# A change to a kernel

A Trainium2 kernel in raw Bass. Each change is traced through the code before it is run; then its result is given, and at the end why.

## The inputs

From the reference program:

~~~python
D_MODEL = 1024
BATCH = 1
SEQ = 512
DEPTH = 2
GRID_W = 64
N_MEM = 256
EPS = 1e-6
POOL_WIDTH = D_MODEL // 2
POOL_GROUPS = 4
POOL_GROUP_W = POOL_WIDTH // POOL_GROUPS
POOL_WINDOWS = (2, 4, 8, 16)
MLA_HEADS = 8
MLA_NOPE = 64
MLA_ROPE = 32
MLA_V = 64
MLA_QK = MLA_NOPE + MLA_ROPE
Q_LORA = D_MODEL // 4
KV_LORA = D_MODEL // 8
ROPE_THETA = 10000.0
Q_BLOCK = 128
W_IN_EVEN = POOL_WIDTH + Q_LORA + KV_LORA + MLA_ROPE
MIX_EVEN = POOL_WIDTH + MLA_HEADS * MLA_V
NA_HEADS = 16
NA_HEAD_DIM = 64
NA_KH = 8
NA_KW = 16
NA_WIDTH = NA_HEADS * NA_HEAD_DIM
MEM_HEADS = 4
MEM_HEAD_DIM = D_MODEL // MEM_HEADS
D_FF = 4 * D_MODEL
CTX_LEN = 256
N_RET_HEADS = 4
RET_HEAD_DIM = 128
N_GLA_HEADS = 4
GLA_KEY_DIM = 64
GLA_VAL_DIM = 128
GLA_GATE_RANK = 16
GLA_GATE_NORM = 16.0
D_FF_2 = 4 * D_MODEL
CHUNK = 64
ROPE_BASE = 10000.0
LN2 = 0.6931471805599453
RET_W = N_RET_HEADS * RET_HEAD_DIM
GLA_K = N_GLA_HEADS * GLA_KEY_DIM
GLA_V = N_GLA_HEADS * GLA_VAL_DIM
MIX_W = RET_W + GLA_V
def setup_inputs(seed=0):
    out = dict(first_inputs(seed))
    for name, value in second_inputs(seed + 1).items():
        if name != "x":
            out[name + "_2"] = value
    return out
def setup_inputs(seed=0):
    import zlib
    import numpy as np
    out = dict(_drawn_inputs(seed))
    spreads = {}
    factors = {'mix_norm_g': 4.163,
     'xattn_norm_g': 8.0,
     'mem_q_g': 8.0,
     'mem_tok_norm_g': 8.0,
     'mem_k_g': 8.0,
     'pool_scale': 4.696,
     'q_lora_g': 8.0,
     'kv_lora_g': 8.0,
     'mla_q_g': 8.0,
     'mla_k_g': 8.0,
     'na_q_g': 8.0,
     'na_k_g': 8.0,
     'na_rpb': 7.082,
     'ctx_2': 2.776,
     'norm1_g_2': 8.0,
     'gla_gate_b_2': 8.0,
     'gla_norm_g_2': 28.604,
     'norm2_g_2': 8.0,
     'final_g_2': 7.203}
    for name, (base, spread) in spreads.items():
        noise = np.random.default_rng([zlib.crc32(name.encode()), seed]).standard_normal(out[name].shape)
        drawn = base * np.exp(spread * noise) if base else spread * noise
        out[name] = jnp.asarray(drawn.astype(out[name].dtype))
    for name, factor in factors.items():
        out[name] = (out[name] * factor).astype(out[name].dtype)
    return out
~~~

## The kernel

This version passes the check below. Parts that the changes do not touch are left out, as marked.

~~~python
from contextlib import ExitStack
import concourse.bass as bass
import numpy as np
from concourse import mybir
F = mybir.dt.float32
R = mybir.dt.float32r
ALU = mybir.AluOpType
ACT = mybir.ActivationFunctionType
AX = mybir.AxisListType.X
EPS = 1e-6
S, C, D = 512, 256, 1024
NEG = -1.0e30
# ... lines 13 to 33 left out
        self.eng, self.ins = eng, ins
    def then_inc(self, *label):
        g = self.eng
        g.n += 1
        if self.ins is not None:
            self.ins.then_inc(g.sem, 1)
        g.name(label, g.sem, g.n)
class Transfer:
    def __init__(self, eng, ins):
        self.eng, self.ins = eng, ins
    def then_inc(self, sem, *label):
        g = self.eng
        g.sent[id(sem)] = g.sent.get(id(sem), 0) + 16
        if self.ins is not None:
            self.ins.then_inc(sem, 16)
        g.name(label, sem, g.sent[id(sem)])
# ... lines 50 to 58 left out
    def wait_ge(self, *label):
        if label and self.e is None:
            return
        sem, value = self.counts[label] if label else (self.sem, self.n)
        if self.seen.get(id(sem), 0) < value:
            self.seen[id(sem)] = value
            if self.e is not None:
                self.e.wait_ge(sem, value)
    def matmul(self, o, l, r, start, stop):
        return Issued(self, self.e and self.e.matmul(o, l, r, start=start, stop=stop, skip_group_check=True))
    def transpose(self, o, i, ident):
        return Issued(self, self.e and self.e.transpose(o, i, ident))
    def activation(self, o, i, f, **kw):
        return Issued(self, self.e and self.e.activation(o, i, f, **kw))
# ... lines 73 to 83 left out
    def tensor_copy(self, o, a):
        return Issued(self, self.e and self.e.tensor_copy(o, a))
# ... lines 86 to 93 left out
    def dma_start(self, dst, src):
        return Transfer(self, self.e and self.e.dma_start(dst, src))
# ... lines 96 to 99 left out
        self.bank, self.ps, self.t0, self.n, self.opens = bank, ps, t0, n, opens
# ... lines 101 to 103 left out
        self.m, self.c0, self.views = m, c0, views
# ... lines 105 to 107 left out
        self.pairs, self.tiles = [], []
# ... lines 109 to 114 left out
def program(nc, A, out):
# ... lines 116 to 118 left out
    s_pe, s_act, s_dve, s_sp, s_pool = sem("pe_done"), sem("act_done"), sem("dve_done"), sem("sp_done"), sem("pool_done")
# ... lines 120 to 128 left out
    s_ctx = sem("ctx_landed")
    s_ret = [sem("ret_rope_landed0"), sem("ret_rope_landed1")]
    s_drel = [sem("ret_distance_landed0"), sem("ret_distance_landed1")]
    s_up = [sem("gate_up_landed0"), sem("gate_up_landed1")]
# ... lines 133 to 141 left out
    def place(shape, dt=F, offset=None):
        names[0] += 1
        n = int(np.prod(shape[1:])) * 4
        if offset is None:
            offset, at[0] = at[0], at[0] + (n + 31) // 32 * 32
        assert offset + n <= end, (shape, offset, n, end)
        return nc.alloc_sbuf_tensor_at(f"t{names[0]}", shape, dt, offset=offset)
# ... lines 149 to 163 left out
    X = place([128, 8, S])
    YB = at[0]
    Y = place([128, 4096])
    CX = Y[:, 0:2048].rearrange("p (k t) -> p k t", k=8)
# ... lines 168 to 175 left out
    MOD = [place([128, 48, 2]) for _ in range(2)]
    GM = place([128, 4, 8])
# ... lines 178 to 180 left out
    RS = [place([128, S]) for _ in range(2)]
    TMP = [place([128, S]) for _ in range(2)]
    ST4 = [place([128, 4]) for _ in range(8)]
    EP = place([128, 1])
    DYN = at[0]
    HR2 = place([128, 2, 8, S + C], R, DYN)
    HR1 = place([128, 2, 8, S], R, DYN)
    D1 = DYN + 2 * 8 * (S + C) * 4
    D1S = DYN + 2 * 8 * S * 4
    P = [ctx.enter_context(nc.psum_tensor(f"ps{i}", [128, 512], F)) for i in range(8)]
    def cst(name, rows_=128, cols=None):
        o = COFF[name]
        w = dict(CSTS)[name] if cols is None else cols
        return CST[0:rows_, o:o + w]
# ... lines 195 to 201 left out
    def block(w, k0, kc, c0, n):
        blocks.append((rows(w)[:, k0:k0 + kc, c0:c0 + n], kc, n))
        return len(blocks) - 1
    def feat(i, ms, segs, c0s=None):
        u = Use(len(uses), i, blocks[i][1], blocks[i][2])
        uses.append(u)
        for x in range(0, len(ms), 2):
            base = 3 * setno[0]
            setno[0] ^= 1
            pair = []
            for y, m in enumerate(ms[x:x + 2]):
                views = []
                for (t0, n) in segs:
                    if n == 512:
                        views.append(View(base + y, P[base + y][:, :], t0, n, True))
                    else:
                        views.append(View(base + 2, P[base + 2][:, 256 * y:256 * y + 256], t0, n, y == 0))
                pair.append(Tile(m, 128 * (x + y) if c0s is None else c0s[x + y], views))
            u.pairs.append(pair)
            u.tiles += pair
        u.segs = segs
        return u
# ... lines 224 to 226 left out
        u.segs, n = segs, len(segs)
# ... lines 228 to 230 left out
        u.pairs = [[t] for t in u.tiles]
# ... lines 232 to 241 left out
    def cols(w, c0s):
        return [block(w, 0, 8, c0, 256) for c0 in c0s]
    def two(b):
        return [2 * b, 2 * b + 1]
    def by_stream(i, ms, segs):
        return [feat(i, ms, [s]) for s in segs]
# ... lines 248 to 257 stand in the diff
                up(j + 1)
            f2[j] = []
            for b in range(2):
                i, ms = block(w2, 4 * j, 4, 512 * b, 512), list(range(4 * b, 4 * b + 4))
                f2[j] += by_stream(i, ms, segs) if (j, b) == (7, 1) else [feat(i, ms, segs)]
        return f1, f2
    q4 = [0, 256, 512, 768]
    U = Tiles()
    bl = cols(A["w_mem_kv"], range(0, 2048, 256))
    U.kvk = [feat(bl[b], two(b), ctx_only) for b in range(4)]
    U.kvv = [toks(bl[4 + b], [4, 5]) for b in range(4)]
    U.mix_out, U.mq, U.mo, U.ff = {}, {}, {}, {}
    for l in range(2):
        if l == 0:
            bl = cols(A["w_in_e"][0], [672, 512, 0, 256])
# ... lines 273 to 276 left out
        else:
            bl = cols(A["w_qkv_o"][0], range(0, 3072, 256))
            U.na_qk = [feat(bl[b], two(b), lat) for b in range(8)]
            U.na_v = [toks(bl[8 + b], list(range(4))) for b in range(4)]
            w = A["w_out_o"][0]
        U.mix_out[l] = [feat(i, two(b), lat) for b, i in enumerate(cols(w, q4))]
        U.mq[l] = [feat(i, two(b), lat) for b, i in enumerate(cols(A["w_mem_q"][l], q4))]
        U.mo[l] = [feat(i, two(b), lat) for b, i in enumerate(cols(A["w_mem_o"][l], q4))]
        U.ff[l] = mlp(A["w_ff1"][l], A["w_ff2"][l], lat)
    U.rq, U.rk, U.rv, U.rg, U.gq, U.gk, U.kt, U.gv, U.gg, U.gd, U.out2r, U.out2, U.ff2 = ({} for _ in range(13))
# ... lines 287 to 293 stand in the diff
        U.kt[l] = toks(bl[5], list(range(6)))
        U.gq[l] = feat(bl[6], [0, 1], segs)
        U.gv[l] = [toks(bl[7 + b], list(range(6))) for b in range(2)]
        U.rq[l] = [feat(bl[9 + b], two(b), segs) for b in range(2)]
        U.rk[l] = [feat(bl[11 + b], two(b), both) for b in range(2)]
        U.rv[l] = [toks(bl[13 + b], list(range(6))) for b in range(2)]
        setno[0] = 0
        w = A["w_out_2"][l]
        U.out2r[l] = [single(block(w, 0, 4, 512 * b, 512), list(range(4 * b, 4 * b + 4)), segs) for b in range(2)]
        U.out2[l] = [feat(block(w, 4, 4, 0, 512), [0, 1, 2, 3], segs)] + by_stream(block(w, 4, 4, 512, 512), [4, 5, 6, 7], segs)
        U.ff2[l] = mlp(A["w_mlp1_2"][l], A["w_mlp2_2"][l], segs)
    mod_steps = [s for s in range(32) if s % 4 != 1 or s < 5 or s > 21][:24]
    def whole(u):
        return ("mm", u.n, u.tiles[-1].m)
# ... lines 308 to 317 left out
    ar = Area(D1)
# ... lines 319 to 323 left out
    ar = Area(D1S)
# ... lines 325 to 328 left out
    E0.R, E0.U, E0.U2 = [ar([128, S + 32]) for _ in range(4)], ar([128, S + 32]), ar([128, S + 32])
    E0.PW, E0.RQ, E0.RQS, E0.NRQ = ar([128, 4, 128]), ar([128, 64]), ar([128, 64]), ar([128, 64])
    ar = Area(pt, pt + 16384)
    E0.CQ, E0.CKV, E0.KR, E0.KSQ, E0.SN = ar([128, 2, S]), ar([128, S]), ar([128, S]), ar([128, S]), ar([128, S])
    E0.WKV = ar([128, 1024])
    ar = Area(HRbase := DYN, D1S)
# ... lines 335 to 339 left out
    ar = Area(D1S)
# ... lines 341 to 349 left out
    ar = Area(D1S)
# ... lines 351 to 354 left out
    def ff_area(T, with_ada):
        ar = Area(DYN + 2 * 8 * T * 4)
        f = Tiles()
        f.HID = [ar([128, 2, 4, T], R) for _ in range(2)]
        if with_ada:
            f.ADA = [ar([128, 2048]) for _ in range(2)]
            f.ACC = [ar([128, 2, 256]) for _ in range(2)]
        return f
# ... lines 363 to 369 stand in the diff
    H.Q, H.K, gqk = ar([128, 4, T]), ar([128, 4, T]), ar.at
    H.GQ, H.GK, H.MG = ar([128, 2, T]), ar([128, 2, T]), place([128, 4, T], F, gqk)
    H.RG = [place([128, S], F, ar.at + 2048 * i) for i in range(3)]
    H.KT = ar([128, 6, 256])
    H.GV, H.DT, H.UP, H.DEC = ar([128, 6, 512]), ar([33, T]), ar([33, 512]), ar([128, 2, 12])
    ar = Area(HRbase, D1)
    H.G, H.QD, H.KI = ar([128, 6, 256]), ar([128, 2, T]), ar([128, 2, T])
    H.KE, H.STT, H.O = ar([128, 6, 256]), ar([128, 2, 12, 128]), ar([128, 4, T])
    ar = Area(XB, YB)
    H.V, H.GT = ar([128, 6, 512]), [ar([128, S]) for _ in range(2)]
    ar = Area(YB, YB + 8192)
    H.DR, H.SC = ar([128, XR]), ar([128, S])
    H.RH = place([128, 2, 4, T], R, D1)
    ar = Area(YB + 8192, YB + 16384)
    H.CT, H.GS = ar([128, XR]), [ar([128, 256]) for _ in range(2)]
    ar = Area(D1)
# ... lines 386 to 436 left out
    def gla_banks(l):
        seq, work = [], gla_work(l)
# ... lines 439 to 467 left out
    def tensor(pe):
        free = {b: [] for b in range(8)}
        def opening(b):
            for label in free[b]:
                pe.wait_ge(*label)
# ... lines 473 to 476 left out
        def feature(u, x, ready_k, pairs=None):
            wv = weights(u)
            ss = [v.s for v in u.tiles[0].views]
# ... lines 480 to 510 left out
        def square_sum(key, bank, n, ks, buf, count=8):
            for k in ks:
                if k == 0:
                    opening(bank)
                pe.wait_ge("square", key, k)
                pe.matmul(P[bank][:, 0:n], cst("ones"), buf[k % 2][:, 0:n], k == 0, k == count - 1).then_inc(
                    "sumsq", key, k)
            free[bank] = [("rs", key)]
        def last_sums(key, segs):
            for s, n in segs:
                opening(6 + s)
                pe.wait_ge("added", (key, s), 5)
                pe.matmul(P[6 + s][:, 0:n], cst("ones"), RS[s][:, 0:n], True, False)
                for k in (6, 7):
# ... lines 525 to 532 stand in the diff
                feature(us[s + 1], x, ready_k, us[s + 1].pairs[1:2])
            last_sums(key, [(len(segs) - 1, segs[-1][1])])
        def head_sum(key, bank, ones_, n, rows_, bufs):
            opening(bank)
            for j, b in enumerate(bufs):
                pe.wait_ge("hsq", key, j)
                pe.matmul(P[bank][0:rows_, 0:n], ones_, SQ[b][0:rows_, 0:n], j == 0, j == len(bufs) - 1).then_inc(
                    "hss", key, j)
            free[bank] = [("rs", key)]
        def attention(key, nh, nk, scores, sc_ready, sbanks, tbanks, vw, vm, dst, sb, pt, prep):
# ... lines 543 to 556 left out
            for h in range(-1, nh + 1):
                for q in range(4):
# ... lines 559 to 568 left out
                    if h > 0 and q < vm:
                        g, m = h - 1, q
                        bk = 4 + (g + m) % 2
                        r0, r1, _ = dst(g, m)
# ... lines 573 to 584 left out
        def project_out(us, x, ready_k, key=None, segs=()):
# ... lines 586 to 591 left out
        def feed_forward(ff, tiles, x, ready_k, key, segs, l=None):
            f1, f2 = ff
# ... lines 594 to 661 left out
        free[7] = [("krt",)]
# ... lines 663 to 692 left out
        free[6] = [("rs", "mlar")]
# ... lines 694 to 821 left out
        def neighbour_values(h):
# ... lines 823 to 831 left out
            ins.then_inc("pv", "na", h)
            free[bk] = [("ol", "na", h)]
        for h in range(-1, 17):
# ... lines 835 to 839 left out
                if 0 <= h < 16 and q > 0:
                    neighbour_transposes(h, q - 1)
            if 0 <= h < 16:
# ... lines 843 to 857 stand in the diff
            for part in range(2):
                bk = 2 * (i % 2) + part
                opening(bk)
# ... lines 861 to 866 left out
    def hybrid_tensor(pe, l, feature, tokens, square_sum, opening, free, normed, project_out, feed_forward):
        nkey, segs, tasks = f"n1_{l}", segs_of(l), ret_tasks(l)
        x = normed(nkey)
        def turn(m):
            src = (H.Q if m < 4 else H.K)[:, m % 4, 0:S]
# ... lines 872 to 1050 left out
    def scalar(act):
        done = [-1]
        sq_free = {0: None, 1: None}
        rs_free = {0: None, 1: None}
# ... lines 1055 to 1064 left out
        def start(u):
            convert(u.i + 1)
        def square(j, src, n, rows_, label, *after):
# ... lines 1068 to 1072 left out
        def squares_of(key, bufs, src, n, ks, after):
            for k in ks:
                if bufs is SQ:
                    square(k % 2, src[:, k, :], n, 128, ("square", key, k), after(k))
                    sq_free[k % 2] = ("sumsq", key, k)
                else:
                    if k >= 2:
                        act.wait_ge("sumsq", key, k - 2)
                    act.wait_ge(*after(k))
                    act.activation(bufs[k % 2][:, 0:n], src[:, k, :], ACT.Square).then_inc("square", key, k)
        def square_of(key, s, src, n, k, after):
# ... lines 1084 to 1092 left out
            act.wait_ge(*after)
            act.activation(o[:, 0:n], src[:, k, :], ACT.Square).then_inc("square", (key, s), k)
# ... lines 1095 to 1098 left out
        def roots(items, inv_n):
            for (key, ps, rows_, r, label) in items:
                if rs_free[r] is not None:
                    act.wait_ge(*rs_free[r])
                act.wait_ge(*label)
                act.activation(RS[r][0:rows_, 0:ps.shape[-1]], ps, ACT.Ln, bias=EP[0:rows_, 0:1], scale=inv_n).then_inc(
                    "ln", key)
            for (key, ps, rows_, r, label) in items:
# ... lines 1107 to 1115 stand in the diff
                    j = k % 2
                    act.wait_ge("nv", key, k, s)
                    o, v = hr[:, 0, k, t0:t0 + n], TMP[j][:, 0:n]
                    if cols is not None:
                        act.activation(blocked(o), by_columns(v), ACT.Copy).then_inc("nhi", key, k, s)
                    elif sh is None:
# ... lines 1122 to 1127 stand in the diff
            for j, b in enumerate(bufs):
                square(b, srcs[j], n, 128, ("hsq", key, j), after[j])
                sq_free[b] = ("hss", key, j)
        def head_root(key, ps, r, inv_n, last, free):
            roots([(key, ps, 128, r, ("hss", key, last))], inv_n)
            rs_free[r] = free
        def scaled_root(key, ps, r, free):
            act.wait_ge(*rs_free[r])
            act.wait_ge("mean", key)
            act.activation(RS[r][:, :], ps, ACT.Ln).then_inc("ln", key)
            act.wait_ge("ln", key)
            act.activation(RS[r][:, :], RS[r][:, :], ACT.Exp, scale=-0.5).then_inc("guess", key)
            rs_free[r] = free
        def raise_tile(key, gain, k, after, cols=None):
# ... lines 1142 to 1151 left out
        def attention(key, nh, nk, sbanks, tbanks, scale, biased, vm, dst, out_hr, sb, pt, prep):
# ... lines 1153 to 1162 left out
            for h in range(-1, nh + 1):
                for q in range(4):
# ... lines 1165 to 1178 left out
                    if h > 0 and q < vm:
# ... lines 1180 to 1182 left out
                        act.activation(out_hr[r0:r1, 0, k, 0:S], P[4 + (g + m) % 2][r0:r1, :], ACT.Copy).then_inc(
# ... lines 1184 to 1190 left out
        def project_out(us, key, streams, gain=None):
            for b, u in enumerate(us):
                start(u)
                for t in u.tiles:
                    for z, v in enumerate(t.views):
                        dst, n = streams[v.s]
# ... lines 1197 to 1202 stand in the diff
            def up_late(j):
                for u in f1[j]:
                    start(u)
                    if u is f1[0][0]:
                        roots([((nkey, 0), P[6][:, :], 128, 0, ("sumsq", (nkey, 0), 7))], 1.0 / D)
                    convert(u.i + 2)
                    for x, t in enumerate(u.tiles):
                        act.wait_ge("ev", u.n, t.m, 0)
                        act.activation(TMP[x][:, :], TMP[x][:, :], ACT.Square).then_inc("sqr", key, j, t.m, 0)
                        if j >= 2:
                            act.wait_ge(*whole(f2[j - 2][1]))
                        act.wait_ge("sqr", key, j, t.m, 0)
                        act.activation(tiles.HID[j % 2][:, 0, t.m, :], TMP[x][:, :], ACT.Copy).then_inc("hidden_hi", key, j, t.m, 0)
# ... lines 1216 to 1239 left out
            for j in range(8):
                if j < 7:
                    up(j + 1)
                for b, u in enumerate(f2[j]):
                    start(u)
                    if j == 7:
                        if l is not None:
                            rs_free[0] = ("ev", f1[7][1].n, 3, 0)
                        for t in u.tiles:
                            if key == "mix1":
                                raise_tile(key, "mix_g1", t.m, ("ev", u.n, t.m, 0), by_columns)
# ... lines 1251 to 1256 stand in the diff
            act.activation(K0.MT[:, k, :], P[k % 4][:, 0:C], ACT.Copy).then_inc("memT_out", k)
        act.wait_ge("eps")
        squares_of(("mem", 0), SQ, K0.MT, C, range(8), lambda k: ("memT_out", k))
        convert(0)
        act.wait_ge("vec_in")
        norm("mem", [(P[6], C, S, None)], HR2, [])
# ... lines 1263 to 1289 left out
        act.activation(E0.KR[64:96, :], u.tiles[1].views[0].ps[96:128, :], ACT.Copy).then_inc("ev", u.n, 7, 0)
# ... lines 1291 to 1317 left out
        sq_free[0] = sq_free[1] = ("psum", 11)
        rs_free[0] = ("kf", 7)
# ... lines 1320 to 1359 left out
                act.activation(MA.Q[:, 2 * b, :], u.tiles[0].views[0].ps, ACT.Copy).then_inc("ev", u.n, 2 * b, 0)
# ... lines 1361 to 1379 left out
                act.activation(O1.Q[:, m, 0:448], u.tiles[0].views[0].ps[:, 64:512], ACT.Copy).then_inc("ev", u.n, m, 0)
            else:
                act.activation(O1.K[:, m - 8, :], u.tiles[0].views[0].ps, ACT.Copy).then_inc("ev", u.n, m, 0)
# ... lines 1383 to 1402 left out
        for h in range(-1, 17):
            for q in range(4):
# ... lines 1405 to 1409 left out
                if h > 0 and q == 1:
                    g = h - 1
                    r0 = 64 * (g % 2)
                    act.wait_ge("pv", "na", g)
                    act.activation(by_columns(O1.M[r0:r0 + 64, 0, g // 2, :]), blocked(P[4 + g % 2][r0:r0 + 64, :]), ACT.Copy).then_inc(
                        "oh", "na", g)
            if 0 <= h < 16:
                for z in range(2):
                    act.wait_ge("tp", "na", h, z)
                    if h >= 2:
                        act.wait_ge("pv", "na", h - 2)
# ... lines 1421 to 1444 stand in the diff
                        act.activation(dst[:, t.m, v.t0:v.t0 + v.n], v.ps, ACT.Silu).then_inc("ev", u.n, t.m, z)
        act.exp_ln_tables()
        u = U.gd[l]
        start(u)
        act.wait_ge(*ready(u, u.tiles[0]))
        for z, v in enumerate(u.tiles[0].views):
            act.activation(H.DT[0:32, v.t0:v.t0 + v.n], v.ps[96:128, :], ACT.Copy).then_inc("ev", u.n, 0, z)
# ... lines 1452 to 1565 left out
        def gla_high(x):
# ... lines 1567 to 1569 left out
            act.activation(HR2[:, 0, 4 + h, t0:t0 + n], H.MG[:, h, t0:t0 + n], ACT.Copy, scale=-1.0).then_inc("chi", l, 4 + h, z)
        for mixer, u in mixed_units(l):
            {"ret": ret, "gla": gla, "out": out_half}[mixer](u)
        gla_high(len(sums) - 1)
        for z in range(2):
            sq_free[z], rs_free[z] = ("gnormed", l, len(sums) - 1), ("fdone", l, 3, len(segs) - 1)
# ... lines 1576 to 1582 stand in the diff
        done = [-1]
        def convert(upto):
            while done[0] < min(upto, len(blocks) - 1):
# ... lines 1586 to 1592 left out
        def start(u):
            convert(u.i + 1)
        def newton_begin(items, inv_n):
            for (key, ps, r) in items:
                dve.wait_ge("ln", key)
                dve.tensor_scalar(ps, ps, inv_n, EPS, ALU.mult, ALU.add).then_inc("mean", key)
        def newton_end(items):
            for (key, ps, r) in items:
# ... lines 1601 to 1604 left out
                dve.tensor_tensor(ps, ps, r, ALU.mult).then_inc()
                dve.wait_ge()
                dve.scalar_tensor_tensor(r, ps, 1.5, r, ALU.add, ALU.mult).then_inc("rs", key)
# ... lines 1608 to 1615 stand in the diff
                v, hi, lo = TMP[x % 2][:, 0:n], hr[:, 0, k, t0:t0 + n], hr[:, 1, k, t0:t0 + n]
                dve.wait_ge("nhi", key, k, s)
                if cols is not None:
                    dve.tensor_tensor(blocked(lo), by_columns(v), blocked(hi.bitcast(F)), ALU.subtract).then_inc("nlo", key, k, s)
                elif sh is None:
                    dve.tensor_tensor(lo, v, hi.bitcast(F), ALU.subtract).then_inc("nlo", key, k, s)
                else:
                    dve.scalar_tensor_tensor(lo, v, sh(k), hi.bitcast(F), ALU.add, ALU.subtract).then_inc("nlo", key, k, s)
            for x, (k, s) in enumerate(seq):
                ps, n, t0, src, g, sh = streams[s]
# ... lines 1626 to 1632 stand in the diff
                if x >= 2:
                    dve.wait_ge("nlo", key, *seq[x - 2])
                dve.scalar_tensor_tensor(TMP[x % 2][:, 0:n], src[:, k, :], g(k), RS[s][:, 0:n], ALU.mult, ALU.mult).then_inc(
                    "nv", key, k, s)
                if k > 0:
                    low(x - 1)
            low(len(seq) - 1)
        def head_norm(key, ps, r, inv_n, srcs, gains):
            newton([(key, ps, RS[r][:, 0:ps.shape[-1]])], inv_n)
            dve.wait_ge("rs", key)
            for j, (s, g) in enumerate(zip(srcs, gains)):
                dve.scalar_tensor_tensor(s, s, g, RS[r][:, 0:ps.shape[-1]], ALU.mult, ALU.mult).then_inc("hn", key, j)
# ... lines 1645 to 1652 left out
        def lower_tile(key, gain, k, cols=None):
# ... lines 1654 to 1659 left out
        def attention(key, nh, nk, sbanks, scale, bias, vm, dst, out_hr, sb, prep, biased_by=None):
# ... lines 1661 to 1702 left out
        def add_to(u, streams, after=None, gain=None, tiles=None):
            for t in u.tiles if tiles is None else tiles:
                dve.wait_ge(*ready(u, t))
                for z, v in enumerate(t.views):
                    dst = streams[v.s][0][:, t.m, :]
                    if after is not None:
                        dve.wait_ge(*after(t.m, v.s))
                    if gain is None:
                        dve.tensor_tensor(dst, v.ps, dst, ALU.add).then_inc("ev", u.n, t.m, z)
                    else:
                        dve.scalar_tensor_tensor(dst, v.ps, gain(t.m, v.s), dst, ALU.mult, ALU.add).then_inc("ev", u.n, t.m, z)
# ... lines 1714 to 1720 stand in the diff
        def feed_forward(ff, tiles, key, streams, l=None, gain=None):
            f1, f2 = ff
            step = [0]
# ... lines 1724 to 1755 left out
            def up(j):
                for u in f1[j]:
# ... lines 1758 to 1773 left out
                    for t in u.tiles:
                        for z, v in enumerate(t.views):
# ... lines 1776 to 1779 left out
                            dve.tensor_tensor(hid[:, 1, t.m, v.t0:v.t0 + v.n], TMP[x][:, 0:v.n],
                                              hid[:, 0, t.m, v.t0:v.t0 + v.n].bitcast(F), ALU.subtract).then_inc(
                                "hidden", key, j, t.m, v.s)
                    if l is None:
                        modulate()
            up(0)
            for j in range(8):
                if j < 7:
# ... lines 1788 to 1794 stand in the diff
                        for k in range(4 * b, 4 * b + 4):
                            lower_tile("mix1", "mix_g1", k, by_columns)
                    modulate()
        dve.memset(EP[:, :], EPS).then_inc("eps")
        dve.memset(ZB[0:1, :], 0.0).then_inc("zeros")
        for k in range(1, 8, 2):
            dve.wait_ge("memT", k)
            dve.tensor_copy(K0.MT[:, k, :], P[k % 4][:, 0:C]).then_inc("memT_out", k)
# ... lines 1803 to 1824 left out
                dve.tensor_copy(memK[:, t.m, :], t.views[0].ps).then_inc("ev", u.n, t.m, 0)
# ... lines 1826 to 1837 left out
                    dve.tensor_copy(memV[:, t.m - 4, 256 * b:256 * b + 256], t.views[0].ps).then_inc("ev", u.n, t.m, 0)
# ... lines 1839 to 1844 left out
        dve.tensor_copy(E0.CKV[:, :], u.tiles[0].views[0].ps).then_inc("ev", u.n, 6, 0)
# ... lines 1846 to 1849 left out
            dve.tensor_copy(E0.CQ[:, t.m - 4, :], t.views[0].ps).then_inc("ev", u.n, t.m, 0)
# ... lines 1851 to 1919 left out
        project_out(U.mix_out[0], [(X, S)], key="xat0", norm_gain="xat_g0")
# ... lines 1921 to 1931 left out
                dve.tensor_copy(MA.Q[:, 2 * b + 1, :], u.tiles[1].views[0].ps).then_inc("ev", u.n, 2 * b + 1, 0)
# ... lines 1933 to 1956 left out
                dve.tensor_copy(O1.Q[:, m, 0:448], u.tiles[1].views[0].ps[:, 64:512]).then_inc("ev", u.n, m, 0)
            else:
                dve.tensor_copy(O1.K[:, m - 8, :], u.tiles[1].views[0].ps).then_inc("ev", u.n, m, 0)
# ... lines 1960 to 1999 left out
        for h in range(-1, 17):
            if h == 15:
                divide(15, 3)
            for q in range(4):
# ... lines 2004 to 2014 left out
                if h > 0 and q == 1:
                    g = h - 1
                    r0 = 64 * (g % 2)
                    dve.wait_ge("oh", "na", g)
                    dve.tensor_tensor(by_columns(O1.M[r0:r0 + 64, 1, g // 2, :]), blocked(P[4 + g % 2][r0:r0 + 64, :]),
# ... lines 2020 to 2029 stand in the diff
        dve.wait_ge("rs", ("fin", 0))
        dve.wait_ge(*whole(U.ff2[1][1][7][1]))
        for k in range(8):
            dve.scalar_tensor_tensor(XN[:, k, :], X[:, k, :], vec("fin_g", k), RS[0][:, :], ALU.mult, ALU.mult).then_inc(
# ... lines 2034 to 2037 left out
    def hybrid_vector(dve, l, start, newton, norm, add_to, project_out, feed_forward):
        nkey, segs, tasks = f"n1_{l}", segs_of(l), ret_tasks(l)
        def modulation(which, name):
            dve.wait_ge("mod", l, 23)
            o = 24 * which
            for c in range(2):
                dve.scalar_tensor_tensor(GM[:, c, :], MOD[l][:, o + 8:o + 16, c], 1.0, vec(name, 0, 8), ALU.add, ALU.mult).then_inc(
                    "gm", l, which, c)
# ... lines 2046 to 2055 stand in the diff
            dve.wait_ge("rot", l, m)
            dve.tensor_tensor(v, P[6 + m % 2][:, :], H.CT[:, S:2 * S], ALU.mult).then_inc("rotv", l, m)
            dve.tensor_tensor(x, x, H.CT[:, 0:S], ALU.mult).then_inc()
            dve.wait_ge()
            dve.tensor_tensor(x, x, v, ALU.add).then_inc("turned", l, m)
# ... lines 2061 to 2065 left out
                    dve.tensor_copy(dst[:, t.m, 256 * b:256 * b + 256], t.views[0].ps).then_inc("ev", u.n, t.m, 0)
# ... lines 2067 to 2075 left out
                dve.tensor_copy(H.GK[:, t.m, v.t0:v.t0 + v.n], v.ps).then_inc("ev", u.n, t.m, z)
# ... lines 2077 to 2087 left out
                        dve.tensor_copy(H.K[:, t.m, v.t0:v.t0 + v.n], v.ps).then_inc("ev", u.n, t.m, z)
# ... lines 2089 to 2157 left out
        streams = [(X, S), (CX, C)][:len(segs)]
# ... lines 2159 to 2232 left out
        def gather(d, y):
            i, par = work[y]
            ov = H.O[:, :, 128 * i:128 * i + 128].rearrange("p (x q) k -> p x q k", q=2)[:, :, par, :]
            pv = P[gb["gout", d, y]][:, 0:256].rearrange("p (h k) -> p h k", h=2)
# ... lines 2237 to 2246 left out
        def gla(u):
# ... lines 2248 to 2272 left out
            elif u[0] == "sum" and u[1] >= 1:
# ... lines 2274 to 2282 left out
                dve.scalar_tensor_tensor(v, s, -1.5, v, ALU.add, ALU.mult).then_inc("gnormed", l, x)
                if x > 0:
                    gla_low(x - 1)
        def gla_low(x):
# ... lines 2287 to 2289 left out
            dve.scalar_tensor_tensor(HR2[:, 1, 4 + h, t0:t0 + n], H.MG[:, h, t0:t0 + n], -1.0,
                                     HR2[:, 0, 4 + h, t0:t0 + n].bitcast(F), ALU.mult, ALU.subtract).then_inc("clo", l, 4 + h, z)
        for mixer, u in mixed_units(l):
            {"ret": ret, "gla": gla, "out": out_half}[mixer](u)
        gla_low(len(sums) - 1)
# ... lines 2295 to 2301 stand in the diff
            for k, s in [(k, s) for k in (1, 2, 3) for s in range(len(segs))] + [(k, s) for s in range(len(segs)) for k in (4, 5)]:
                n = segs[s]
                if k == 1:
                    pl.wait_ge("square", (key, s), 0)
                else:
                    pl.wait_ge("added", (key, s), k - 1)
                pl.wait_ge("square", (key, s), k)
                pl.tensor_tensor(RS[s][:, 0:n], RS[s][:, 0:n], (SQ, SQC)[s][k % 2][:, 0:n], ALU.add).then_inc(
                    "added", (key, s), k)
        pl.wait_ge(*whole(U.kvv[3]))
# ... lines 2312 to 2412 left out
    def sync(sp):
        done = [-1]
        def stream(upto):
            while done[0] < min(upto, len(blocks) - 1):
                done[0] += 1
                i = done[0]
                src, kc, n = blocks[i]
# ... lines 2420 to 2422 left out
        def before(u):
            stream(u.i + 1)
# ... lines 2425 to 2450 left out
        for y, r in enumerate((64, 96, 0, 32)):
            src = E0.KRR[64:96, :].rearrange("p (a t) -> p a t", a=1).broadcast_to([32, 4, S])
# ... lines 2453 to 2459 left out
        sp.wait_ge(*whole(U.ff[0][1][7][1]))
        sp.dma_start(O1.MASK[:, :], A["namask"]).then_inc(s_mask, "mask_in")
        sp.wait_ge("bounce", 12)
        for h in range(16):
            if h == 2:
                before(U.mix_out[1][0])
            if h >= 2:
                sp.wait_ge("bias", h - 2, 1)
            for part in range(2):
                src = bass.AP(b.tensor, 128 + 64 * 465 * h + 224 - 8 * part, [[3689, 8], [464, 8], [1, 264]])
                t = sp.dma_start(O1.BT[h % 2][64 * part:64 * part + 64, 0:264], src)
                if part == 0:
# ... lines 2472 to 2481 stand in the diff
                sp.wait_ge(*whole(U.ff2[0][1][7][-1]))
            sp.dma_start(H.CT[:, 0:S], A["cos2d"]).then_inc(s_ret[l])
            sp.dma_start(H.CT[:, S:2 * S], A["sin2d"]).then_inc(s_ret[l], "ret_rope", l)
            sp.dma_start(H.UP[:, :], A[f"up{l}"]).then_inc(s_up[l], "gate_up", l)
            before(U.gk[l])
            sp.wait_ge(*(("c_away", l) if l == 0 else ("nv", f"n1_{l}", 7, 1)))
            sp.dma_start(H.DR[:, :], A["drel"]).then_inc(s_drel[l], "ret_distance", l)
        stream(len(blocks))
        for i in range(4):
            for part in range(2):
                sp.wait_ge("out_part", i, part)
            sp.dma_start(out[0, 128 * i:128 * i + 128, :], OT[i][:, :]).then_inc(s_out, "stored", i)
        sp.wait_ge("stored", 3)
# ... lines 2495 to 2497 left out
    with nc.Block() as blk:
        @blk.sync
        def _(e):
            sync(Engine(e, s_sp, counts))
        @blk.tensor
        def _(e):
            tensor(Engine(e, s_pe, counts))
        @blk.scalar
        def _(e):
            scalar(Engine(e, s_act, counts))
        @blk.vector
        def _(e):
            vector(Engine(e, s_dve, counts))
        @blk.gpsimd
        def _(e):
# ... lines 2513 to 2547 left out
    cl, key = (i // 64 * 8 + i % 8)[:, None], np.arange(256) // 64 * 8 + np.arange(256) % 8
# ... lines 2549 to 2559 left out
    ar = (row[None, :] * fr[:, None]).astype(f4).astype(np.float64)
# ... lines 2561 to 2573 left out
def lay_out(inputs):
# ... lines 2575 to 2577 left out
    two = {"mix_g": "mix_norm_g", "xat_g": "xattn_norm_g", "ff_g": "ff_norm_g", "mq_g": "mem_q_g",
           "n1_g": "norm1_g_2", "n2_g": "norm2_g_2", "gla_g": "gla_norm_g_2", "ada_b": "ada_b_2"}
    v = {}
    for n, src in two.items():
# ... lines 2582 to 2611 left out
def build(nc, arrays):
    A = {n: nc.dram_tensor(f"in_{n}", x.shape, F, kind="ExternalInput").ap() for n, x in arrays.items()}
    for name, n in (("x_away", 4096), ("c_away", 2048), ("gates_away", 6144)):
        A[name] = nc.dram_tensor(name, (128, n), F).ap()
    A["bounce"] = nc.dram_tensor("bounce", (16 * 64 * 465 + 256,), F).ap()
# ... lines 2617 to 2626 left out
~~~

## The check

Each version is built for the chip and then run in the instruction-level simulator with its race detector on. The run must end, and the outputs must be finite and agree with the reference within bounds. A version can fail by a data race, a semaphore race, a deadlock, NaN or inf, wrong values, a read of memory that it has not written, or a refusal by the build. The simulator fills memory that was never written with NaN and refuses most reads of bytes that still belong to an earlier tile. The race detector takes semaphore waits and drains, with what follows from them, as order. Queue order serves between TensorE's matmuls and transposes, except in the row-tile case below; on another engine it does not order a compute instruction's write after an earlier compute instruction's read, whatever the distance. It also counts as data races, when nothing orders them, two engines on one PSUM bank and 32-partition quadrant, reads included; two matmuls from different row tiles of one tiling mode into one bank and quadrant; and two Pool instructions in which different Q7 cores both read or both write the same 16 partitions, the cores being counted from each operand's start partition. A wait on an engine's compute instruction covers its earlier compute instructions. Most reads of SBUF or PSUM bytes last written under another tensor's name are refused, padding included.

## Change 1, to the kernel above

~~~diff
--- before.py
+++ after.py
@@ -248,10 +248,8 @@
     def mlp(w1, w2, segs):
         f1, f2 = {}, {}
         def up(j):
-            f1[j] = []
-            for b in range(2):
-                i = block(w1, 0, 8, 512 * j + 256 * b, 256)
-                f1[j] += by_stream(i, two(b), segs) if (j, b) == (0, 0) else [feat(i, two(b), segs)]
+            bl = [block(w1, 0, 8, 512 * j + 256 * b, 256) for b in range(2)]
+            f1[j] = [feat(bl[b], two(b), ss) for ss in ([[s] for s in segs] if j == 0 else [segs]) for b in range(2)]
         up(0)
         for j in range(8):
             if j < 7:
@@ -287,7 +285,7 @@
     for l in range(2):
         segs = both if l == 0 else lat
         bl = cols(A["w_in_2"][l], [1536, 1792, 3072, 3328, 3360, 2304, 2048, 2560, 2816, 0, 256, 512, 768, 1024, 1280])
-        U.rg[l] = by_stream(bl[0], [0, 1], segs) + [feat(bl[1], [2, 3], segs)]
+        U.rg[l] = [feat(bl[b], two(b), [s]) for s in segs for b in range(2)]
         U.gg[l] = [feat(bl[2 + b], two(b), segs) for b in range(2)]
         U.gd[l] = feat(bl[4], [0], both, [128])
         U.gk[l] = feat(bl[5], [0, 1], both)
@@ -363,7 +361,7 @@
     FF1, FF2 = ff_area(S, True), ff_area(S + C, False)
     SQC = [place([128, C], F, D1 + 49152 + 1024 * i) for i in range(2)]
     ar = Area(D1)
-    CIN = [ar([128, D]) for _ in range(2)]
+    CIN = [place([128, D], F, D1 + 51200 + 4096 * i) for i in range(2)]
     T = S + C
     ar = Area(D1)
     H = Tiles()
@@ -525,8 +523,20 @@
                     pe.wait_ge("square", (key, s), k)
                     pe.matmul(P[6 + s][:, 0:n], cst("ones"), (SQ, SQC)[s][k % 2][:, 0:n], False, k == 7).then_inc("sumsq", (key, s), k)
                 free[6 + s] = [("eb" if key in ("xat0", "xat1") else "rs", (key, s))]
+        def context_transposes(ks):
+            banks = [2, 5] + [t.views[0].bank for t in U.ff[1][1][7][1].pairs[0]]
+            for k in ks:
+                bk = banks[k % 4]
+                opening(bk)
+                pe.wait_ge("ctx_in", 1)
+                for i in range(2):
+                    ins = pe.transpose(P[bk][:, 128 * i:128 * i + 128], CIN[i][:, 128 * k:128 * k + 128], cst("ident"))
+                ins.then_inc("ctxT", k)
+                free[bk] = [("ctxT_out", k)]
         def stream_by_stream(us, x, ready_k, key, segs):
             feature(us[0], x, ready_k)
+            if key == "n1_0":
+                context_transposes(range(4))
             for s, (t0, n) in enumerate(segs[1:]):
                 feature(us[s + 1], x, ready_k, us[s + 1].pairs[0:1])
                 last_sums(key, [(s, segs[s][1])])
@@ -843,15 +853,8 @@
                 neighbour_transposes(h, 3)
         project_out(U.mix_out[1], O1.M, lambda kk, ss: [("ol", "na", 2 * kk), ("ol", "na", 2 * kk + 1)])
         memory_attention(1)
-        pe.wait_ge("ctx_in", 1)
-        for k in range(8):
-            bk = k % 4
-            opening(bk)
-            for i in range(2):
-                ins = pe.transpose(P[bk][:, 128 * i:128 * i + 128], CIN[i][:, 128 * k:128 * k + 128], cst("ident"))
-            ins.then_inc("ctxT", k)
-            free[bk] = [("ctxT_out", k)]
-        square_sum(("n1_0", 1), 7, C, range(8), TMP)
+        context_transposes(range(4, 8))
+        square_sum(("n1_0", 1), 7, C, range(8), SQC)
         for l in range(2):
             hybrid_tensor(pe, l, feature, tokens, square_sum, opening, free, normed, project_out, feed_forward)
         for i in range(4):
@@ -1107,9 +1110,17 @@
                 act.wait_ge("ln", key)
                 o = RS[r][0:rows_, 0:ps.shape[-1]]
                 act.activation(o, o, ACT.Exp, scale=-0.5).then_inc("guess", key)
-        def norm(key, streams, hr, hr_free, cols=None):
+        rooted = set()
+        def early_root(key, s, n, bank=None):
+            if (key, s) not in rooted:
+                rooted.add((key, s))
+                bk = {"mem": 6, "mix0": 7}.get(key, 6 + s)
+                roots([((key, s), P[bk][:, 0:n], 128, s, ("sumsq", (key, s), 7))], 1.0 / D)
+        def norm(key, streams, hr, hr_free, cols=None, only=(0, 1), middle={}):
             for s, (ps, n, t0, sh) in enumerate(streams):
-                roots([((key, s), ps[:, 0:n], 128, s, ("sumsq", (key, s), 7))], 1.0 / D)
+                if s not in only:
+                    continue
+                early_root(key, s, n)
                 for label in hr_free:
                     act.wait_ge(*label)
                 for k in range(8):
@@ -1122,6 +1133,8 @@
                         act.activation(o, v, ACT.Copy).then_inc("nhi", key, k, s)
                     else:
                         act.activation(o, v, ACT.Identity, bias=sh(k)).then_inc("nhi", key, k, s)
+                    if s == 0 and k in middle:
+                        middle[k]()
             for s in range(len(streams)):
                 rs_free[s] = ("nlo", key, 7, s)
         def head_squares(key, bufs, srcs, n, after):
@@ -1197,6 +1210,8 @@
                         if gain is not None:
                             raise_tile(key, gain, t.m, ("ev", u.n, t.m, 0))
                         square_of(key, v.s, dst, n, t.m, ("ev", u.n, t.m, z))
+                        if v.s == 1 and t.m == 5:
+                            early_root(key, 0, S)
         def feed_forward(ff, tiles, nkey, key, segs, streams, l=None):
             f1, f2 = ff
             at_t = [0]
@@ -1251,6 +1266,8 @@
                             for z, v in enumerate(t.views):
                                 dst, n = streams[v.s]
                                 square_of(key, v.s, dst, n, t.m, ("ev", u.n, t.m, z))
+                                if v.s == 1 and t.m == 5:
+                                    early_root(key, 0, S)
         act.wait_ge("mem_in")
         for k in range(0, 8, 2):
             act.wait_ge("memT", k)
@@ -1421,24 +1438,32 @@
                     act.activation(O1.PT[h % 2][:, z, :], P[(2, 3, 7)[(2 * h + z) % 3]][:, :], ACT.Copy).then_inc("pt", "na", h, z)
         project_out(U.mix_out[1], "xat1", [(X, S)], "xat_g1")
         memory_attention(1)
+        banks = [2, 5] + [t.views[0].bank for t in U.ff[1][1][7][1].pairs[0]]
+        act.wait_ge("pv", ("xat", 1), 3, 1)
         for k in range(0, 8, 2):
+            if k == 4:
+                early_root("n1_0", 0, S)
             act.wait_ge("ctxT", k)
-            act.wait_ge("pv", ("xat", 1), 3, 1)
-            act.activation(CX[:, k, :], P[k % 4][:, 0:C], ACT.Copy).then_inc("ctxT_out", k)
-        squares_of(("n1_0", 1), TMP, CX, C, range(8), lambda k: ("ctxT_out", k))
+            act.activation(CX[:, k, :], P[banks[k % 4]][:, 0:C], ACT.Copy).then_inc("ctxT_out", k)
+        squares_of(("n1_0", 1), SQC, CX, C, range(8), lambda k: ("ctxT_out", k))
         for l in range(2):
-            hybrid_scalar(act, l, start, square, sq_free, rs_free, roots, norm, project_out, feed_forward)
+            hybrid_scalar(act, l, start, square, sq_free, rs_free, roots, norm, project_out, feed_forward, early_root)
         roots([(("fin", 0), P[6][:, :], 128, 0, ("sumsq", ("fin", 0), 7))], 1.0 / D)
         for i in range(4):
             act.wait_ge("outT", i, 0)
             act.activation(OT[i][:, 0:512], P[2 * (i % 2)][:, :], ACT.Copy).then_inc("out_part", i, 0)
-    def hybrid_scalar(act, l, start, square, sq_free, rs_free, roots, norm, project_out, feed_forward):
+    def hybrid_scalar(act, l, start, square, sq_free, rs_free, roots, norm, project_out, feed_forward, early_root):
         nkey, segs, tasks = f"n1_{l}", segs_of(l), ret_tasks(l)
         hr_free = [whole(U.ff[1][1][7][1]) if l == 0 else whole(U.ff2[0][1][7][-1])]
-        norm(nkey, [(P[6], S, 0, lambda k: MOD[l][:, k, 0:1]), (P[7], C, S, lambda k: MOD[l][:, k, 1:2])], HR2, hr_free)
+        streams = [(P[6], S, 0, lambda k: MOD[l][:, k, 0:1]), (P[7], C, S, lambda k: MOD[l][:, k, 1:2])]
+        norm(nkey, streams, HR2, hr_free, only=(0,), middle={3: lambda: start(U.rg[l][0]), 5: lambda: early_root(nkey, 1, C)})
+        if l == 0:
+            norm(nkey, streams, HR2, hr_free, only=(1,))
         for us, dst in ((U.rg[l], H.Q), (U.gg[l], H.K)):
             for u in us:
                 start(u)
+                if l == 1 and u is U.rg[l][1]:
+                    norm(nkey, streams, HR2, hr_free, only=(1,))
                 for t in u.tiles:
                     act.wait_ge(*ready(u, t))
                     for z, v in enumerate(t.views):
@@ -1576,7 +1601,8 @@
         streams = [(X, S), (CX, C)][:len(segs)]
         project_out(U.out2[l], f"n2_{l}", streams)
         norm(f"n2_{l}", [(P[6 + s], n, (0, S)[s], lambda k, s=s: MOD[l][:, 24 + k, s:s + 1]) for s, (_, n) in enumerate(streams)],
-             HR2, [whole(U.out2[l][-1])])
+             HR2, [whole(U.out2[l][-1])], middle={3: lambda: start(U.ff2[l][0][0][0])} | (
+                 {5: lambda: early_root(f"n2_{l}", 1, C)} if l == 0 else {}))
         feed_forward(U.ff2[l], FF2, f"n2_{l}", "n1_1" if l == 0 else "fin", [n for _, n in segs], streams)
     RANGES = ((640, 1152), (256, 640), (1152, 1408), (0, 256))
     def vector(dve):
@@ -1608,8 +1634,14 @@
         def newton(items, inv_n):
             newton_begin(items, inv_n)
             newton_end(items)
-        def norm(key, streams, hr, lo_free=(), cols=None):
-            seq = [(k, s) for s in range(len(streams)) for k in range(8)]
+        rooted = set()
+        def early_newton(key, s, n):
+            if (key, s) not in rooted:
+                rooted.add((key, s))
+                bk = {"mem": 6, "mix0": 7}.get(key, 6 + s)
+                newton([((key, s), P[bk][:, 0:n], RS[s][:, 0:n])], 1.0 / D)
+        def norm(key, streams, hr, lo_free=(), cols=None, only=(0, 1), between=None):
+            seq = [(k, s) for s in range(len(streams)) if s in only for k in range(8)]
             def low(x):
                 k, s = seq[x]
                 ps, n, t0, src, g, sh = streams[s]
@@ -1626,7 +1658,9 @@
                 if k == 0:
                     if x > 0:
                         low(x - 1)
-                    newton([((key, s), ps[:, 0:n], RS[s][:, 0:n])], 1.0 / D)
+                        if between is not None:
+                            between()
+                    early_newton(key, s, n)
                     for label in lo_free if x == 0 else ():
                         dve.wait_ge(*label)
                 dve.wait_ge("rs", (key, s))
@@ -1714,7 +1748,10 @@
         def project_out(us, streams, gain=None, after=None, key=None, norm_gain=None):
             for b, u in enumerate(us):
                 start(u)
-                add_to(u, streams, after, gain)
+                for pair in u.pairs:
+                    add_to(u, streams, after, gain, pair)
+                    if pair[1].m == 5 and pair[0].views[0].s == 1:
+                        early_newton(f"n2_0", 0, S)
                 if key is not None:
                     for k in two(b):
                         lower_tile(key, norm_gain, k)
@@ -1788,7 +1825,10 @@
                     up(j + 1)
                 for b, u in enumerate(f2[j]):
                     start(u)
-                    add_to(u, streams, (lambda m, z: ("ev", f2[j - 1][min(b, 1)].n, m, z)) if j > 0 else None, gain)
+                    for pair in u.pairs:
+                        add_to(u, streams, (lambda m, z: ("ev", f2[j - 1][min(b, 1)].n, m, z)) if j > 0 else None, gain, pair)
+                        if pair[1].m == 5 and pair[0].views[0].s == 1:
+                            early_newton("n1_1", 0, S)
                     if l is not None and j < 7:
                         convert(u.i + 2)
                     if key == "mix1" and j == 7:
@@ -2020,10 +2060,12 @@
                                       by_columns(O1.M[r0:r0 + 64, 0, g // 2, :].bitcast(F)), ALU.subtract).then_inc("ol", "na", g)
         project_out(U.mix_out[1], [(X, S)], key="xat1", norm_gain="xat_g1")
         memory_attention(1)
+        banks = [2, 5] + [t.views[0].bank for t in U.ff[1][1][7][1].pairs[0]]
+        dve.wait_ge("pv", ("xat", 1), 3, 1)
         for k in range(1, 8, 2):
             dve.wait_ge("ctxT", k)
-            dve.wait_ge("pv", ("xat", 1), 3, 1)
-            dve.tensor_copy(CX[:, k, :], P[k % 4][:, 0:C]).then_inc("ctxT_out", k)
+            dve.tensor_copy(CX[:, k, :], P[banks[k % 4]][:, 0:C]).then_inc("ctxT_out", k)
+        early_newton("n1_0", 0, S)
         for l in range(2):
             hybrid_vector(dve, l, start, newton, norm, add_to, project_out, feed_forward)
         newton([(("fin", 0), P[6][:, :], RS[0][:, :])], 1.0 / D)
@@ -2046,10 +2088,12 @@
             dve.wait_ge("gm", l, which, 1)
         hr_free = [whole(U.ff[1][1][7][1]) if l == 0 else whole(U.ff2[0][1][7][-1])]
         modulation(0, f"n1_g{l}")
-        if l == 0:
-            dve.wait_ge("sumsq", (nkey, 1), 7)
+        def next_weights():
+            start(U.rg[l][0])
+            if l == 1:
+                start(U.rg[l][1])
         norm(nkey, [(P[6], S, 0, X, lambda k: GM[:, 0, k:k + 1], lambda k: MOD[l][:, k, 0:1]),
-                    (P[7], C, S, CX, lambda k: GM[:, 1, k:k + 1], lambda k: MOD[l][:, k, 1:2])], HR2, hr_free)
+                    (P[7], C, S, CX, lambda k: GM[:, 1, k:k + 1], lambda k: MOD[l][:, k, 1:2])], HR2, hr_free, between=next_weights)
         def turned(m):
             x = (H.Q if m < 4 else H.K)[:, m % 4, 0:S]
             v = TMP[m % 2][:, :]
@@ -2295,7 +2339,7 @@
         project_out(U.out2[l], streams, gain1, lambda m, z: ("ev", U.out2r[l][m // 4].n, m, z))
         modulation(1, f"n2_g{l}")
         norm(f"n2_{l}", [(P[6 + s], n, (0, S)[s], src, lambda k, s=s: GM[:, s, k:k + 1], lambda k, s=s: MOD[l][:, 24 + k, s:s + 1])
-                         for s, (src, n) in enumerate(streams)], HR2, [whole(U.out2[l][-1])])
+                         for s, (src, n) in enumerate(streams)], HR2, [whole(U.out2[l][-1])], between=lambda: start(U.ff2[l][0][0][0]))
         feed_forward(U.ff2[l], FF2, "n1_1" if l == 0 else "fin", streams, None, lambda m, z: MOD[l][:, 40 + m, z:z + 1])
     def gpsimd(pl):
         def add_squares(key, segs):
@@ -2472,10 +2516,11 @@
                     t.then_inc(s_bias[h % 2])
                 else:
                     t.then_inc(s_bias[h % 2], "bias_in", h)
+        before(U.ff[1][1][1][1])
+        for i in range(2):
+            sp.dma_start(CIN[i][:, :], A["ctx_2"][0, 128 * i:128 * i + 128, :]).then_inc(s_ctx, "ctx_in", i)
         before(U.ff[1][1][7][1])
         sp.wait_ge(*whole(U.ff[1][1][7][1]))
-        for i in range(2):
-            sp.dma_start(CIN[i][:, :], A["ctx_2"][0, 128 * i:128 * i + 128, :]).then_inc(s_ctx, "ctx_in", i)
         for l in range(2):
             if l == 1:
                 before(U.ff2[0][1][7][-1])
~~~

### Trace

1. The diff, hunk by hunk.
 - `mlp.up`: both blocks for a j are made first; at j == 0 the uses go stream by stream.
 - `U.rg[l]`: one use per (stream, block), four at l = 0 and two at l = 1.
 - `CIN`: moved from `Area(D1)` to D1+51200 and D1+55296, 4096 bytes each.
 - PE: `context_transposes`, banks 2, 5 and the two banks of the last ff use's first pair; k 0..3 run inside `stream_by_stream`, k 4..7 after `memory_attention(1)`; the context square sum now uses `SQC`.
 - ACT: `early_root`, and `norm` gains `only` and `middle`; RS, P[6], P[7].
 - ACT `project_out`/`feed_forward`: early roots at m == 5 of stream 1.
 - ACT context copies: new banks, squares into `SQC`; the l = 1 context norm is placed later.
 - DVE: `early_newton`, `only`/`between`, per-pair `add_to`, new copy banks, `start` between streams.
 - SP: the `ctx_in` loads move ahead of `before(U.ff[1][1][7][1])` and its mm wait.

2. Use order. `bl` is created in the same block order as before, so weight block numbers stay put. For `U.rg[0]` the uses become (s0,b0), (s0,b1), (s1,b0), (s1,b1). `convert(u.i + 1)` only moves forward through `done[0]`, so returning to b0 at the third use asks for nothing new. Whether a weight slot still holds b0 then depends on `weights` and on the ring depth, whose lines are left out. No finding rests on it.

3. Is there a cycle in the context banks? The last ff use has m = 4..7, two pairs on sets that alternate, so the first pair is on banks 0,1 or 3,4. Banks 2 and 5 are the shared half-width banks. First trips: k = 0 on bank 2, k = 1 on bank 5, k = 2 and 3 on the pair's banks, whose `opening` waits for evacuation of that pair. `last_sums` follows k = 3 on PE. ACT copies k = 0 and 2, and only then at k == 4 calls `early_root("n1_0", 0, S)`, which needs "sumsq" 7 from `last_sums`. PE's k = 4 needs "ctxT_out" 0, already done by ACT. DVE copies 1, 3, 5, 7 before `early_newton`. PE's k = 5 needs "ctxT_out" 1 and k = 7 needs "ctxT_out" 3, both ahead of any wait on the Newton step. No cycle shows.

4. Is the bank shared with a reader? Transpose 4 reuses bank 2 behind `free[bk] = [("ctxT_out", k)]`, so PE and the copying engine do not meet on it. Banks 6 and 7 are not in the list. That closes by the `opening(bk)` line.

5. The squares in `SQC`: `squares_of` takes the branch that is not `SQ`, and for k >= 2 waits `"sumsq", key, k - 2` before writing `bufs[k % 2]`. PE waits "square" k before reading. Slots 0 and 1, each 256 floats, n = C = 256: the width fits. `SQC` is D1+49152..51200, and `CIN[0]` begins at D1+51200, so they touch without overlap.

6. The new place of `CIN`, in bytes from DYN. D1 = DYN + 49152. `CIN[0]` is DYN+100352..104448 and `CIN[1]` is DYN+104448..108544. Does FF1 reach it? `ff_area(S, True)` starts at DYN+32768; HID takes 2 x 16384, ADA 2 x 8192 and ACC 2 x 2048, so it ends at DYN+86016. The ff that runs meanwhile does not touch `CIN`, which is why the load could be made early. Earlier contents from O1 or MA in these bytes are on lines left out.

7. What comes next in those bytes? H begins at `Area(D1)`. Sums with T = 768:
 - Q 12288, K 24576
 - GQ 30720, GK 36864
 - KT 43008
 - GV 55296
 - DT 58368
 - UP 60416
 - DEC 60512.
 So `CIN[0]`, D1+51200..55296, lies within GV, and `CIN[1]`, D1+55296..59392, covers DT and the first 1024 bytes of UP. The old `CIN`, D1..8192, lay within H.Q only, which no DMA at this point writes. Is any H tile here written early?

8. H.UP is written by a DMA: `sp.dma_start(H.UP[:, :], A[f"up{l}"])`. For l = 0 the SP sequence is `before(U.ff[1][1][7][1])`, `sp.wait_ge(*whole(U.ff[1][1][7][1]))`, then the loop; the two extra lines belong to `if l == 1`, so CT, CT and UP are issued at once. The hunk's ten old lines match lines 2472 to 2481, so no line is hidden there. The wait for "c_away" stands after UP and guards DR alone.

9. Which reads of `CIN[1]` share bytes with UP? UP starts at D1+58368, 3072 bytes into `CIN[1]`, that is column 768. Columns 768:1024 are read at k = 6 (768:896) and k = 7 (896:1024) by `pe.transpose(..., CIN[i][:, 128 * k:128 * k + 128], ...)` with i = 1. UP covers partitions 0..32; the transposes read all 128. The bytes overlap.

10. Does a wait order them? Transposes 6 and 7 are in `context_transposes(range(4, 8))`, issued after `memory_attention(1)`, thus after the last ff mm. SP's latest wait is for that very mm, "mm" of `U.ff[1][1][7][1]`, which does not cover PE instructions issued after it. PE waits "ctx_in" 1, which concerns the load and not UP. SP waits for neither "ctxT" nor "ctxT_out" before UP. Could the ctx load's completion help? It orders load before transpose only. So the UP write and the k = 6, 7 reads are unordered. The Trainium skill's DMA page says that the ordering a kernel author has between DMAs is the completion semaphore and a wait before issue; here SP has no wait for the transposes before it issues UP.

11. How would it show? If UP lands first, the transposes read gate weights in place of context; if not, the read and the write are merely unordered. In both cases the detector has a write and a read of the same bytes with no path between them. A stale-name refusal, if the check refuses a transpose's read of such bytes at all, is possible only if UP's data precedes k = 6.

12. The other H tiles: GV is filled by evacuations of `U.gv[0]`, which need the norm and so "sumsq" of the context, itself after all transposes. That closes. DT rows 0..31 are written by ACT after the same chain; the row 32 writer is on lines left out.

13. The remaining places. `early_root`/`early_newton` record `(key, s)` in `rooted`, so a root is made once, and each key has its own bank number 6 + s. Per-pair `add_to` keeps the tile order of `u.tiles`. `norm(..., only=(1,))` at l = 1 runs after `start(U.rg[1][1])`, and DVE's `next_weights` starts the same use ahead of its second stream, so both sides convert before waiting on the context norm. No fault is visible.

14. Weighing: the first fault found, present on every schedule, is the UP load for l = 0 writing D1+58368..59392 while transposes 6 and 7 of the context still read it. The unordered pair does not depend on timing. Forecast: a data race in SBUF between SP's DMA and PE.

Verdict before the run: it fails with a data race (chance of passing: 4 in 100).

### Result

The version failed with a data race.

~~~text
RaceCondition: Single-core race (core 0)
READ(t97_145) without proper synchronization with prior op WRITE(t109_157) that updates gate_up_landed0 to 16, but this READ only waited on gate_up_landed0 >= 0. The prior op is SDMA packets on HWDGE queue of SP (qSPDynamicHW) engines 0,1,2,3,4,5,6,7,8,9,10 (#174 on engine 0).
Prior Instruction I-488 :  SP DMACopy out=[dt.float32@t109_157_set:[[512, 33], [1, 512]]] in=[dt.float32@in_up0_set:[[512, 33], [1, 512]]] queue=qSPDynamicHW mode=Copy oob_is_err=True cce_op=AluOpType.bypass single_packet=False ant_dge_precooked=True  update:S[gate_up_landed0]+=16
Current Instruction I-8132 :  PE Matmult out=[dt.float32@ps0_set+128:[[512, 128], [1, 128]]] in=[dt.float32@t7_55_set:[[1360, 128], [1, 128]], dt.float32@t97_145_set+768:[[1024, 128], [1, 128]]] start_tensor_calc=True stop_tensor_calc=True is_transpose=True tile_size=(128, 128) tile_position=(0, 0)  update:S[pe_done]++1
~~~

## Trying a fix

Steps 7 to 10 found it: I-488 writes H.UP (t109_157) and lifts gate_up_landed0 to 16; I-8132 is the k = 6 transpose, reading CIN[1] (t97_145) from column 768. The repair gives CIN bytes that no early load enters, which clears DT as well.

~~~diff
--- before.py
+++ after.py
@@ -362,5 +362,5 @@
     SQC = [place([128, C], F, D1 + 49152 + 1024 * i) for i in range(2)]
     ar = Area(D1)
-    CIN = [place([128, D], F, D1 + 51200 + 4096 * i) for i in range(2)]
+    CIN = [place([128, D], F, D1 + 40960 + 4096 * i) for i in range(2)]
     T = S + C
     ar = Area(D1)
~~~

CIN now fills D1+40960..49152, above FF1's end at D1+36864 and directly below SQC. Later it meets only H.KT and H.GV, evacuated after the context norm, hence after all transposes. UP and DT lie clear, and no wait is added, so no cycle arises. The risk is an older O1 or MA tile in these bytes, or a second fault hidden so far, such as a bank or root race further on. Chance of passing: 77 in 100.

The patched version passed the check.

The pass on the simulator, with no chip run, confirms that the move cures the race; order and early load stay, and nothing is given up. One claim of the forecast is false: "Later it meets only H.KT and H.GV". `H.RG[2]` at D1+40960..43008 and `FF2.HID`, which ends at D1+49152, also lie there. What left-out lines place in those bytes stays unread.

## Why change 1 failed

A DMA's write and an engine's read of the same bytes need an order through semaphore waits or drains, direct or by way of other engines; the rule comes from the check. Before the change the UP load stood in the same place, and `CIN` in D1..D1+8192, inside `H.Q`, protected these lines.

On a chip there is no such order either: when UP lands first, partitions 0 to 32 of those columns hold gate weights. How often that happens was not run.

The trace in hindsight. Steps 7 to 10 decided it.

Step 7 is false in one side remark: "lay within H.Q only". `H.RH`, placed at D1, covers those bytes too; its sums and the overlap of `CIN[1]` with `H.UP` hold.

Step 11 is false: "only if UP's data precedes k = 6". Columns 896:1024, read at k = 7, also lie in UP, so k = 6 is not the bound.

Step 13 is false: "each key has its own bank number 6 + s". `{"mem": 6, "mix0": 7}.get(key, 6 + s)` gives "mix0" bank 7 at s = 0, and keys share banks.

Steps 2, 6 and 12 left doubts on unprinted lines. The patched version keeps the use order, so its pass answers step 2 as far as the check goes. It takes `CIN` to other bytes and off `H.DT`, so the run does not settle what lay under the failing version's `CIN`, nor whether the writer of row 32 was ordered against it.

To carry over. When a staging buffer moves within an overlaid area and its reads end later than the wait that precedes a prefetch, sum the overlay's offsets in bytes and check that each later write into the overlapping bytes, by a DMA or by an engine, is ordered after the last read.
